# A change to a kernel

A Trainium2 kernel in Tile. Each change is traced through the code before it is run; then its result is given, and at the end why.

## The inputs

From the reference program:

~~~python
D_MODEL = 1024
BATCH = 1
SEQ = 256
DEPTH = 2
N_Q_HEADS = 8
N_KV_HEADS = 2
HEAD_DIM = 128
Q_GROUP = N_Q_HEADS // N_KV_HEADS
ATTN_WIDTH = N_Q_HEADS * HEAD_DIM
KV_WIDTH = N_KV_HEADS * HEAD_DIM
ROPE_AXIS_DIM = HEAD_DIM // 2
ROPE_THETA = 10000.0
GRID_W = 64
Q_BLOCK = 128
LRU_WIDTH = D_MODEL
LRU_BLOCKS = 8
LRU_BLOCK_W = LRU_WIDTH // LRU_BLOCKS
CONV_WIDTH = 4
CONV_PAD_LEFT = 2
CONV_PAD_RIGHT = 1
LRU_C = 8.0
N_BRANCHES = 2
IN_WIDTH = ATTN_WIDTH + 2 * KV_WIDTH + 2 * LRU_WIDTH + N_BRANCHES * D_MODEL
D_FF = 2816
N_EXPERTS = 8
TOP_K = 2
EXPERT_FF = 3584
N_DENSE = (DEPTH + 1) // 2
N_MOE = DEPTH // 2
N_MOD = 6
NORM_EPS = 1e-6
kernel_name = "hybrid_rglru_gqa_axialrope_moe_encoder"
~~~

The reference program's inputs, by name, type and shape:

~~~text
x: float32 [1, 256, 1024]
c: float32 [1, 1024]
w_mod: float32 [2, 1024, 6144]
b_mod: float32 [2, 6144]
w_in: float32 [2, 1024, 5632]
q_norm_gain: float32 [2, 128]
k_norm_gain: float32 [2, 128]
conv_w: float32 [2, 4, 1024]
conv_b: float32 [2, 1024]
lru_w_a: float32 [2, 2, 8, 128, 128]
lru_b_a: float32 [2, 2, 1024]
lru_w_x: float32 [2, 2, 8, 128, 128]
lru_b_x: float32 [2, 2, 1024]
lru_lambda: float32 [2, 2, 1024]
w_o_attn: float32 [2, 1024, 1024]
w_o_lru: float32 [2, 1024, 1024]
w_out: float32 [2, 1024, 1024]
ffn_w_gate: float32 [1, 1024, 2816]
ffn_w_up: float32 [1, 1024, 2816]
ffn_w_down: float32 [1, 2816, 1024]
router_w: float32 [1, 1024, 8]
router_b: float32 [1, 8]
moe_w_gate: float32 [1, 8, 1024, 3584]
moe_w_up: float32 [1, 8, 1024, 3584]
moe_w_down: float32 [1, 8, 3584, 1024]
final_gain: float32 [1024]
~~~

## The kernel

This version passes the check below. Parts that the changes do not touch are left out, as marked.

~~~python
import contextlib
import numpy as np
import concourse.bass as bass
import concourse.tile as tile
from concourse import mybir
from concourse.bass import ds
F32 = mybir.dt.float32
F32R = mybir.dt.float32r
I32 = mybir.dt.int32
U32 = mybir.dt.uint32
AF = mybir.ActivationFunctionType
OP = mybir.AluOpType
AX = mybir.AxisListType
T = 256
D = 1024
ND = D // 128
# ... lines 17 to 19 left out
E_FF = 3584
# ... lines 21 to 27 left out
_ID, _IOTA = 0, 128
NC_ = 256
def trunk(tc, a, out, dbg=None):
# ... lines 31 to 33 left out
    wts = ctx.enter_context(tc.tile_pool(name="wts", bufs=1))
# ... lines 35 to 37 left out
    V, S, PE, G = nc.vector, nc.scalar, nc.tensor, nc.gpsimd
# ... lines 39 to 50 left out
    def buf(tag, shape, dt=F32, name=None):
        return act.tile(list(shape), dt, name=name or tag, tag=tag, bufs=BUFS.get(tag, 1))
    def big(name, dt=F32, shape=(128, ND, T)):
        return buf("big", shape, dt, name)
    def pm(name, shape):
        return psp.tile(shape, F32, name=name, tag="m", bufs=4)
    def pd(name, shape):
        return psp.tile(shape, F32, name=name, tag="d", bufs=4)
    def axpy(m, r, w):
        V.scalar_tensor_tensor(out=m, in0=r, scalar=w, in1=m, op0=OP.mult, op1=OP.add)
    def load(src, tag, q=None, halves=False):
        r = slot(tag)
        for c in ((slice(0, 1024), slice(1024, 2048)) if halves else (slice(0, 2048),)):
            (q or nc.sync).dma_start(out=r[:, c], in_=src[:, c])
        return r
    def split_act(hi, lo, src):
        S.copy(hi, src)
        V.tensor_tensor(out=lo, in0=src, in1=hi.bitcast(F32), op=OP.subtract)
    class Unit:
# ... lines 70 to 73 left out
        def __init__(self, src, mm_hi, mm_lo, post=None):
            self.src, self.mm_hi, self.mm_lo, self.post = src, mm_hi, mm_lo, post
    ON_V, ON_G = [(V, 0, 2048)], [(G, 0, 2048)]
    BOTH = [(V, 0, 1408), (G, 1408, 2048)]
    HALVES = [(V, 0, 704), (G, 704, 1024), (V, 1024, 1728), (G, 1728, 2048)]
    class Run:
        def __init__(self, units, raw, wl, nxt=(), carry=((), {}, {}), engs=None, extra={}):
            self.units, self.tag, self.wl, self.nxt, self.engs, self.extra = units, raw, wl, nxt, engs or (ON_V,), extra
            self.la = len(SLOTS[wl]) - 1
            self.pe_at, self.ev_at, self.on, self.last_at = {}, {}, {}, {}
            self.raw, self.hi, self.lo = list(carry[0]), dict(carry[1]), dict(carry[2])
            self.i = 0
        def total(self):
            return len(self.units) + len(self.nxt)
        def carry(self):
            n = len(self.units)
            return (self.raw[n:],) + tuple({j - n: v for j, v in d.items() if j >= n} for d in (self.hi, self.lo))
        def at(self, u, pe=None, ev=None):
            if pe:
                self.pe_at.setdefault(u, []).append(pe)
            if ev:
                self.ev_at.setdefault(u, []).append(ev)
        def defer(self, pe=None, ev=None, d=1):
            self.at(self.i + d, pe, ev)
        def place(self, j):
            return j - sum(x < j for x in self.extra)
        def ahead(self, i):
            n = len(self.raw)
            while n in self.extra or self.place(n) < self.place(i + self.la + 1) + len(SLOTS[self.tag]):
                n += 1
            return n
        def loads(self, upto):
            while len(self.raw) < min(upto, self.total()):
                j, n = len(self.raw), len(self.units)
                src = self.units[j].src if j < n else self.nxt[j - n]
                if j in self.extra:
                    nc.sync.dma_start(out=self.extra[j], in_=src)
                    self.raw.append(self.extra[j])
                else:
                    self.raw.append(load(src, self.tag, halves=self.halves(j)))
        def halves(self, j):
            return j < len(self.units) and self.units[j].halves
        def make_hi(self, j):
            if j < self.total() and j not in self.hi:
                self.hi[j] = slot("wh")
                for c in ((slice(0, 1024), slice(1024, 2048)) if self.halves(j) else (slice(0, 2048),)):
                    S.copy(self.hi[j][:, c], self.raw[j][:, c])
        def make_lo(self, j):
            if j < self.total() and j not in self.lo:
                self.lo[j] = slot(self.wl)
                for eng, c0, c1 in self.on.get(j, HALVES if self.halves(j) else self.engs[j % len(self.engs)]):
                    eng.tensor_tensor(out=self.lo[j][:, c0:c1], in0=self.raw[j][:, c0:c1],
                                      in1=self.hi[j][:, c0:c1].bitcast(F32), op=OP.subtract)
# ... lines 127 to 132 left out
        def go(self, upto=None):
            upto = len(self.units) if upto is None else upto
            while self.i < upto:
# ... lines 136 to 149 left out
                for f in self.pe_at.pop(i, []):
# ... lines 151 to 154 left out
                for f in self.ev_at.pop(i, []) + self.last_at.pop(i, []):
# ... lines 156 to 161 left out
    xT = act.tile([128, ND, T], F32, name="xT", tag="xT", bufs=1)
# ... lines 163 to 167 left out
    ident = con[:, _ID:_ID + 128]
    iota = con[:, _IOTA:_IOTA + 128]
    crow = act.tile([128, D], F32, name="crow", tag="row", bufs=1)
    modc = [cst.tile([128, 48], F32, name=f"modc{l}") for l in range(2)]
    class Mod:
        def __init__(self, l, i):
            self.l, self.i = l, i
            self.c = modc[l][:, 4 * i:4 * i + 4]
            self.r = [None, None]
        def load1(self, hv, q=None, tag="mod", halves=False):
            self.r[hv] = load(a["w_mod"][self.l, self.i, hv], tag, q, halves)
        def cols(self, j):
            return self.r[j // 2][:, (j % 2) * D:(j % 2 + 1) * D], self.c[:, j:j + 1]
        def sum(self, j):
            r, c = self.cols(j)
            V.scalar_tensor_tensor(out=r, in0=r, scalar=1.0, in1=crow, op0=OP.mult, op1=OP.mult, accum_out=c)
        def mul(self, j):
            r, c = self.cols(j)
            G.tensor_tensor(out=r, in0=r, in1=crow, op=OP.mult)
        def add(self, j):
            r, c = self.cols(j)
# ... lines 189 to 196 left out
    def mod_task(run, u0, m, n, tag="mod"):
        run.at(u0 - 1, ev=lambda: m.load1(0, G, tag))
        if tag != "mod1":
            run.at(u0 - 1, ev=lambda: m.load1(1, G, tag))
# ... lines 201 to 203 left out
        if tag == "mod1":
            run.at(u0 + 2, ev=lambda: m.load1(1, G, tag))
# ... lines 206 to 210 left out
    def rsqrt(y, x, scale, eng=V, tag="rq"):
        n = x.shape[1]
        m = buf(tag + "m", [128, 8])[:, 0:n]
        u = buf(tag + "u", [128, 8])[:, 0:n]
        V.tensor_scalar(m, x, scale, EPS, op0=OP.mult, op1=OP.add)
        yi = y.bitcast(I32)
        V.tensor_scalar(yi, m.bitcast(I32), 1, None, op0=OP.logical_shift_right)
        V.tensor_scalar(yi, yi, -1.0, float(0x5f3759df), op0=OP.mult, op1=OP.add)
        for _ in range(3):
# ... lines 220 to 227 left out
    class Norm:
        def __init__(self, bank=pd, rw=None):
            self.p, self.bank, self.rw, self.begun = None, bank, rw, False
        def square(self, f):
            sq = buf("t1k", [128, T], name="sq")
            S.activation(sq, xT[:, f, :], AF.Square)
            return sq
        def pair(self, f):
            sq = buf("t2k", [128, 2, T], name="sq2")
            S.activation(sq, xT[:, f:f + 2, :], AF.Square)
            return sq
        def mm(self, o, lhsT, rhs, last):
            if self.p is None:
                self.p = self.bank("ssq", [128, 9, 2])
            PE.matmul(o(self.p), lhsT, rhs, start=not self.begun, stop=last, skip_group_check=True)
            self.begun = True
        def sums(self, sq, last=False):
# ... lines 245 to 262 left out
        def scale(self, bank):
            self.root()
            dg = buf("t1k", [128, 2, 128], name="dg")
            V.tensor_tensor(out=dg, in0=ident[:, None, :].to_broadcast([128, 2, 128]),
                            in1=self.rs[:, :, None].to_broadcast([128, 2, 128]), op=OP.mult)
            self.rb = bank("rb", [128, T])
            PE.matmul(self.rb, ones, dg.rearrange("p t n -> p (t n)"), start=True, stop=True)
        def split(self, l, sh, sc):
            self.hh, self.hl = big("hh", F32R), big("hl", F32R)
            self.part(l, sh, sc, range(ND), 9)()
            return self.hh, self.hl
        def part(self, l, sh, sc, fs, late=4, room=None):
            prev = []
            def low():
                f, h = prev.pop(0)
# ... lines 278 to 282 left out
            for f in fs:
                if room is None and f % 2 == 0:
                    two = buf("t2k", [128, 2, T], name="h")
                h = room[:, f, :] if room is not None else two[:, f % 2, :]
# ... lines 287 to 293 left out
    def unit_T(src, x, use, last=False, new=False):
        st = {}
        kw = dict(skip_group_check=True)
        def part(fs, w, parts, first):
            w = w.rearrange("p (k f) -> p k f", k=ND)
            for k in range(ND):
                for f in fs:
                    for v, xv in enumerate(parts):
                        PE.matmul(st["p"][f][:, 0, :], w[:, k, f * 128:(f + 1) * 128], xv[:, k, :],
                                  start=(f == fs[0] and k == 0 and v == 0 and first), stop=(not first and k == ND - 1), **kw)
        def mm_hi(w):
            st["w"] = w
            if last:
                st["p"] = [pm("gt", [128, 1, T]), pm("gt", [128, 1, T])]
            else:
                p = pm("gt", [128, 2, T])
# ... lines 310 to 328 left out
    def units_tok(src, x, use):
        st = {}
        def half(hv):
            def go(w, parts, first, last):
                for kk in range(4):
                    for t in range(2):
                        for v, xv in enumerate(parts):
                            PE.matmul(st["p"][t], xv[:, 4 * hv + kk, t * 128:(t + 1) * 128], w[:, kk * 512:(kk + 1) * 512],
                                      start=(first and kk == 0 and v == 0), stop=(last and kk == 3))
            def mm_hi(w):
                if hv == 0:
                    st["p"] = [pm("gk", [128, 512]) for _ in range(2)]
# ... lines 341 to 346 left out
    def mixer(l, nrm, run, U):
# ... lines 348 to 350 left out
        units = run.units
        def h():
            return M["hh"], M["hl"]
        def tiny():
            lam = vec[:, vb + _LAM:vb + _LAM + 16]
            sp = buf("rt", [128, 6, 16], name="sp")
# ... lines 357 to 375 left out
        def tables():
            cs = buf("t2k", [128, 2, 256], name="cs")
            gn = buf("t1k", [128, 2, 128], name="gn")
# ... lines 379 to 382 left out
            for g in range(2):
                for t in range(2):
                    ts = slice(t * 128, (t + 1) * 128)
# ... lines 386 to 391 left out
        def use_xr(b):
            def use(p):
                if b == 0:
                    M["xc"] = buf("big2", [128, ND, T], name="xc")
                xr = buf("t1k", [128, T], name="xr")
                S.copy(xr, p[:, 1, :])
# ... lines 398 to 407 left out
        def lru(hf, u_load, u_gate, u_root, u_scan):
# ... lines 409 to 412 left out
            def gate_pe(e, j):
                def go():
                    p = K["p", e, j] = pd("gate", [128, 2, T])
                    for g in range(2):
                        PE.matmul(p[:, g, :], K["w"][:, g, e, j, :], M["xc"][:, n0 + j, :], start=True, stop=True)
                return go
            def gate_ev(e, j):
                def go():
                    if j == 0:
                        tri = big("tri", F32, (128, 2, 4, T))
# ... lines 423 to 431 left out
                    if j == 3:
                        xc = M["xc"][:, n0:n0 + 4, :]
                        G.tensor_tensor(out=ti, in0=ti, in1=xc, op=OP.mult)
                        G.tensor_tensor(out=ti, in0=ti, in1=xc, op=OP.add)
# ... lines 436 to 441 left out
            def scan(e):
                def go():
                    tr, ti, la = K[e]
                    if hf == 0 and e == 0:
                        M["hs"] = big("hs")
# ... lines 447 to 454 left out
                    else:
                        V.tensor_tensor_scan(out=tr.rearrange("p n t -> p (n t)")[:, ::-1], data0=af[:, ::-1],
                                             data1=uf[:, ::-1], initial=0.0, op0=OP.mult, op1=OP.add)
                        G.tensor_tensor(out=hs, in0=hs, in1=tr, op=OP.add)
# ... lines 459 to 469 left out
        def rope(p, n, g, t, ss):
            sq = buf("t2k", [128, n, 128], name="qsq")
            o = buf("t2k", [128, n, 128], name="qr")
            u = buf("t2k", [128, n, 128], name="qu")
            ts = slice(t * 128, (t + 1) * 128)
# ... lines 475 to 480 left out
            V.tensor_tensor(out=o, in0=p3, in1=tab[:, g, 0, ts][:, None, :].to_broadcast([128, n, 128]), op=OP.mult)
            for s in range(2):
                V.tensor_tensor(out=u5[:, :, :, s, :], in0=p5[:, :, :, 1 - s, :],
                                in1=s4[:, :, s, :][:, None, :, :].to_broadcast([128, n, 2, 32]), op=OP.mult)
            G.tensor_tensor(out=o, in0=o, in1=u, op=OP.add)
            V.tensor_reduce(out=ss, in_=sq, axis=AX.X, op=OP.add)
            return o
        def use_kv(p):
# ... lines 489 to 493 left out
            for t in range(2):
                os.append(rope(p[t][:, 0:256], 2, 1, t, sm[:, 2 * t:2 * t + 2]))
                S.copy(M["vt"][:, t, :], p[t][:, 256:512])
            rk = buf("rsk", [128, 4])
            rsqrt(rk, sm, 1.0 / 128, G, "rp")
            for t in range(2):
                G.tensor_tensor(out=os[t], in0=os[t], in1=rk[:, 2 * t:2 * t + 2][:, :, None].to_broadcast([128, 2, 128]), op=OP.mult)
            def pe():
                M["kp"] = pd("kTp", [128, 2, T])
                for t in range(2):
                    for g in range(2):
                        PE.transpose(M["kp"][:, g, t * 128:(t + 1) * 128], os[t][:, g, :], ident)
            run.defer(pe, lambda: S.copy(M["kT"], M["kp"]), d=2)
        def use_q(c):
            def use(p):
                if c == 0:
                    M["qT"] = big("qT")
                sq = buf("smq", [128, 2, 4])
                def one(t):
                    o = rope(p[t], 4, 0, t, sq[:, t, :])
                    P = {}
                    def pe():
                        P["p"] = pd("qTp", [128, 4, 128])
                        for j in range(4):
                            PE.transpose(P["p"][:, j, :], o[:, j, :], ident)
                    def ev():
                        S.copy(M["qT"][:, 4 * c:4 * c + 4, t * 128:(t + 1) * 128], P["p"])
                        if t == 1:
                            r = M["rq", c] = buf("rsq", [128, 8])
                            rsqrt(r, sq.rearrange("p t h -> p (t h)"), 1.0 / 128, G, "rp")
                            G.tensor_scalar(r, r, 128.0 ** -0.5, None, op0=OP.mult)
                    run.defer(pe, ev, d=2)
                one(0)
                run.defer(ev=lambda: one(1))
            return use
        def heads(h0, u):
# ... lines 530 to 532 left out
            def scores():
                for n in hs:
                    H["s", n] = pd("score", [128, 2, T])
                    for t in range(2):
                        PE.matmul(H["s", n][:, t, :], M["qT"][:, h0 + n, t * 128:(t + 1) * 128], M["kT"][:, g, :],
                                  start=True, stop=True)
            def softmax():
                sc = buf("sc", [128, 3, 2, 2])
                rq = M["rq", c].rearrange("p (t h) -> p t h", t=2)[:, :, h0 % 4:h0 % 4 + 2]
                for n in hs:
                    V.tensor_reduce(out=sc[:, 0, :, n], in_=H["s", n], axis=AX.X, op=OP.max)
                V.scalar_tensor_tensor(out=sc[:, 1], in0=sc[:, 0], scalar=-1.0, in1=rq, op0=OP.mult, op1=OP.mult)
                for n in hs:
                    pr = H["p", n] = buf("t2k", [128, 2, T], name="pr")
# ... lines 547 to 553 left out
                G.tensor_tensor(out=p, in0=p, in1=sc[:, 2, :, 1:2].to_broadcast([128, 2, T]), op=OP.mult)
            def turn_pe():
                for n in hs:
                    H["t", n] = pm("prT", [128, 2, T])
                    for t in range(2):
                        for k in range(2):
                            PE.transpose(H["t", n][:, k, t * 128:(t + 1) * 128],
                                         H["p", n][:, t, k * 128:(k + 1) * 128], ident)
            def turn_ev():
                for n in hs:
                    H["pT", n] = buf("t2k", [128, 2, T], name="pT")
                    S.copy(H["pT", n], H["t", n])
            def values_pe():
                H["y"] = pd("yat", [128, 2, T])
                for n in hs:
                    for k in range(2):
                        PE.matmul(H["y"][:, n, :], M["vt"][:, k, g * 128:(g + 1) * 128], H["pT", n][:, k, :],
                                  start=(k == 0), stop=(k == 1))
            def values_ev():
                if h0 == 0:
                    M["ah"], M["al"] = big("ah", F32R), buf("big2", [128, ND, T], F32R, "al")
# ... lines 575 to 578 left out
        def use_gate(n, b):
            def use(p):
                if b == 0:
                    M[n] = big(n)
                S.activation(M[n][:, 2 * b:2 * b + 2, :], p, AF.Tanh, scale=0.5)
            return use
        def use_xg(b):
            def use(p):
                if b == 0:
                    M["yh"], M["yl"] = big("yh", F32R), big("yl", F32R)
                fs = slice(2 * b, 2 * b + 2)
                ge = buf("t2k", [128, 2, T], name="ge")
# ... lines 591 to 599 left out
        def use_oattn(b):
            def use(p):
                if b == 0:
                    M["mh"], M["ml"] = big("mh", F32R), big("ml", F32R)
                fs = slice(2 * b, 2 * b + 2)
# ... lines 605 to 609 left out
        n2 = Norm(rw=(lambda: R["rw"]) if l else None)
        def use_out(b):
            sq = [None, None]
            def one(p, j):
                f = 2 * b + j
                V.scalar_tensor_tensor(out=xT[:, f, :], in0=p, scalar=modcol(l, 2, f),
                                       in1=xT[:, f, :], op0=OP.mult, op1=OP.add)
# ... lines 617 to 623 left out
            def use(p):
                one(p[:, 0, :], 0)
                one(p[:, 1, :], 1)
# ... lines 627 to 629 left out
                else:
                    G.tensor_tensor(out=M["sq"], in0=M["sq"], in1=s2, op=OP.add)
                if b == 2:
                    G.tensor_tensor(out=M["sq"][:, 0, :], in0=M["sq"][:, 0, :], in1=M["sq"][:, 1, :], op=OP.add)
                run.defer(pe, d=0)
            def use_last(p, j):
                one(p[:, 0, :], j)
# ... lines 637 to 652 left out
        def pre():
            if l:
                nrm.scale(pd)
                nrm.split(1, 0, 1)
            M["hh"], M["hl"] = nrm.hh, nrm.hl
        units[U].pre = pre
# ... lines 659 to 677 left out
    def ffn(nrm, run, U):
        M = {}
        NB = D_FF // 256
        units = run.units
        n1 = Norm(pm)
# ... lines 683 to 688 left out
        def use_up(b):
            def use(p):
                sg = buf("t2k", [128, 2, T], name="sg")
                Ah, Al = (buf("t2k", [128, 2, T], F32R, "A" + v) for v in "hl")
# ... lines 693 to 695 left out
                M["A", b] = Ah, Al
            return use
        def unit_down(b):
            st = {}
            last = b == NB - 1
            def go(v, w, i, dt):
                PE.matmul(M["dac"][dt // 2][:, dt % 2, :], w[:, i * D + dt * 128:i * D + (dt + 1) * 128],
                          M["A", b][v][:, i, :], start=(v == 0 and not st.get("lo") and b == 0 and i == 0 and dt % 2 == 0),
                          stop=(last and i == 1 and bool(st.get("lo"))), skip_group_check=True)
            def mm_hi(w):
                if b == 0:
                    M["dac"] = [pd("dacc", [128, 2, T]) for _ in range(4)]
# ... lines 708 to 752 left out
        def pre():
            nrm.scale(pd)
            M["hh"], M["hl"] = nrm.split(0, 3, 4)
        units[U].pre = pre
# ... lines 757 to 759 left out
    NF = E_FF // 512
    PAIR = 12 * NF
    BLOCKS = NE // 2 * PAIR
    def steps_of(names):
        return [(t[0], t[1], int(t[2:]), b) for t in names for b in range(2 if t[1] == "i" else 1)]
    TOGETHER = ["Ai0", "Bi0"]
    for s_ in range(1, NF):
        TOGETHER += [f"Ai{s_}", f"Ad{s_ - 1}", f"Bi{s_}", f"Bd{s_ - 1}"]
    TOGETHER[-1:] = [f"Ad{NF - 1}", f"Bd{NF - 2}", f"Bd{NF - 1}"]
    TOGETHER = steps_of(TOGETHER)
    ALONE = ["Ai0"]
    for s_ in range(1, NF):
# ... lines 772 to 777 stand in the diff
    def in_order(g):
        X, *u = TOGETHER[g % PAIR // 2]
        return block(2 * (g // PAIR) + (X == "B"), *u, g % 2)
    def ring(g):
        return R["ring"][g % R["size"]]
    def fetch_moe(upto):
        while R["n"] < min(upto, BLOCKS):
            nc.sync.dma_start(out=ring(R["n"]), in_=in_order(R["n"]))
            R["n"] += 1
    def router_dve():
        rw = vec[:, _VR:_VR + 64].rearrange("p (k e) -> p k e", k=ND)
        t = buf("t1k", [128, 8, 8], name="rwt")
        c = buf("rwc", [128, 8])
        V.tensor_tensor(out=t.rearrange("p e k -> p k e"), in0=rw,
                        in1=modc[1][:, 24:32][:, :, None].to_broadcast([128, 8, 8]), op=OP.mult)
        V.tensor_reduce(out=c, in_=t, axis=AX.X, op=OP.add)
        V.tensor_tensor(out=rw, in0=rw, in1=modc[1][:, 32:40][:, :, None].to_broadcast([128, 8, 8]), op=OP.mult)
        R["rw"] = rw
        R["c"] = c
    def router_pe():
        R["p"] = pd("rbias", [128, 8])
        PE.matmul(R["p"], ones, R["c"], start=True, stop=True)
    def router_ev():
        R["b"] = buf("rb", [128, 8])
        V.tensor_tensor(out=R["b"], in0=R["p"], in1=rbrow, op=OP.add)
    def begin0():
        tri = buf("t1k", [128, 128], name="tri")
        nc.sync.dma_start(out=tri, in_=a["tri"])
# ... lines 806 to 811 stand in the diff
    def begin():
        R["ring"] += raws[:3] + [place3(F32)]
        fetch_moe(7)
    def begin2():
        R["acc"] = big("acc", F32, (128, 2, D))
        R["rows"] = {(t, 0): to_rows(t, 0) for t in range(2)}
        for t in range(2):
            V.tensor_copy(R["acc"][:, t, 0:512], R["rows"][t, 0])
    def to_rows(t, q):
        p = pm("rows", [128, 4, 128])
        for j in range(4):
            PE.transpose(p[:, j, :], xT[:, 4 * q + j, t * 128:(t + 1) * 128], ident)
        return p.rearrange("p a b -> p (a b)")
    def moe(nrm):
        tri, all1 = R["tri"][:, 0:128], R["tri"][:, 128:256]
        acc, th = R["acc"], big("th", F32, (128, 2, D))
        for t in range(2):
            R["rows"][t, 1] = to_rows(t, 1)
        for n in ("wh0", "wh1", "wh2", "wl0", "wl1"):
            R["ring"].append(wts.tile([128, 2048], F32, name=n + "r", tag=n, bufs=1))
        R["ring"] += [big("ring", F32, (128, 2048)) for _ in range(2)]
        R["ring"].append(buf("big2", [128, 2048], F32, "ring2"))
        assert len(R["ring"]) == R["size"]
        fetch_moe(R["size"])
        nrm.root()
        for q in range(2):
            for t in range(2):
                S.activation(th[:, t, q * 512:(q + 1) * 512], R["rows"][t, q], AF.Identity, scale=nrm.rs[:, t:t + 1])
        for t in range(2):
            S.copy(acc[:, t, 512:], R["rows"][t, 1])
        lg = buf("lg", [128, 2, 8])
        rt = buf("rt", [128, 2, 8, 8])
        mx, sel, cw, pos, m1, pos2 = (rt[:, :, j, :] for j in range(6))
# ... lines 845 to 847 left out
        def f1(t):
            V.scalar_tensor_tensor(out=lg[:, t, :], in0=nrm.p[:, 0:8, t], scalar=nrm.rs[:, t:t + 1], in1=R["b"],
# ... lines 850 to 856 left out
        def f5(t):
            V.tensor_scalar(sel[:, t, :], iota[:, 0:8], fx[:, t, 0:1], None, op0=OP.is_equal)
            V.tensor_scalar(m1[:, t, :], iota[:, 0:8], fx[:, t, 1:2], None, op0=OP.is_equal)
        tmr = R["tri"][:, 256:272].rearrange("p (t e) -> p t e", t=2)
# ... lines 861 to 865 left out
        pp = pd("posp", [128, 3, 8])
        PE.matmul(pp[:, 0, :], tri, tmr[:, 0, :], start=True, stop=True)
        PE.matmul(pp[:, 1, :], all1, tmr[:, 0, :], start=True, stop=False)
        PE.matmul(pp[:, 1, :], tri, tmr[:, 1, :], start=False, stop=True)
        PE.matmul(pp[:, 2, :], all1, tmr[:, 0, :], start=True, stop=False)
        PE.matmul(pp[:, 2, :], all1, tmr[:, 1, :], start=False, stop=True)
        V.tensor_tensor(out=pw[:, :, 1:2], in0=mx[:, :, 1:2], in1=mx[:, :, 0:1], op=OP.subtract)
        S.activation(pw[:, :, 1:2], pw[:, :, 1:2], AF.Exp)
        S.activation(buf("sqt", [128, 1]), eps, AF.Silu)
        ci = buf("ci", [128, 8], I32)
        V.scalar_tensor_tensor(out=pos, in0=pp[:, 0:2, :], scalar=1.0, in1=tmr.bitcast(F32), op0=OP.add, op1=OP.mult)
# ... lines 877 to 884 stand in the diff
                V.tensor_scalar(oh[:, t, :], iota, (pos2 if second else pos)[:, t, e:e + 1], None, op0=OP.is_equal)
            return oh
        def gather(oh, x, q):
            p = pm("gat", [128, 4, 128])
            for j in range(4):
                k = 4 * q + j
                for t in range(2):
                    PE.matmul(p[:, j, :], th[:, t, k * 128:(k + 1) * 128], oh[:, t, :], start=(t == 0), stop=(t == 1))
            def ev():
                for j in range(4):
# ... lines 895 to 903 left out
        class Flow:
            def __init__(self):
                self.units, self.pe_at, self.ev_at, self.i = [], {}, {}, 0
            def at(self, u, pe=None, ev=None):
                if pe:
                    self.pe_at.setdefault(u, []).append(pe)
                if ev:
                    self.ev_at.setdefault(u, []).append(ev)
            def defer(self, pe=None, ev=None, d=1):
                self.at(self.i + d, pe, ev)
            def gather(self, u, e, x, second=False):
                st = {}
                self.at(u, ev=lambda: st.update(o=pick(e, second)))
                for q in range(2):
                    self.at(u + 1 + q, lambda q=q: st.update({q: gather(st["o"], x, q)}), lambda q=q: st[q]())
            def go(self, raw):
                for i, u in enumerate(self.units):
                    self.i = i
                    u(raw(i))
                    for f in self.pe_at.pop(i, []) + self.ev_at.pop(i, []):
# ... lines 924 to 966 stand in the diff
                else:
                    self.flow.defer(pe, ev)
# ... lines 969 to 1008 stand in the diff
                    cc = slice(c * 512, (c + 1) * 512)
                    V.tensor_tensor(out=acc[:, t, cc], in0=acc[:, t, cc], in1=p[c], op=OP.add)
                    if self.e == NE - 1:
                        finish(t, c)
            def end(self):
                self.rows()
                p = [self.scatter(t, pm) for t in range(2)]
                for t in range(2):
                    self.add(t, p[t])
        fs = buf("fs", [128, 2, 2])
        fgrow = th[:, 0, :]
        def finish(t, c):
            cc = slice(c * 512, (c + 1) * 512)
            S.activation(buf("t2k", [128, 512], name="fsq"), acc[:, t, cc], AF.Square, accum_out=fs[:, t, c:c + 1])
            if c == 0:
                G.tensor_tensor(out=acc[:, t, cc], in0=acc[:, t, cc], in1=fgrow[:, cc], op=OP.mult)
        def gate_row(flow):
            dg = {}
            def diag(q):
                dg[q] = [buf("t1k", [128, 2, 128], name="dg") for _ in range(2)]
                for j in range(4):
                    V.tensor_scalar(dg[q][j // 2][:, j % 2, :], ident, modcol(1, 5, 4 * q + j), None, op0=OP.mult)
            def pe(q):
                if q == 0:
                    dg["p"] = pm("g2", [128, 4, 128])
                for j in range(4):
                    PE.matmul(dg["p"][64 * q:64 * q + 64, j, :], ones[:, 0:64], dg[q][j // 2][:, j % 2, :],
                              start=True, stop=True)
            for q in range(2):
# ... lines 1038 to 1051 stand in the diff
            if p + 1 < NE // 2:
                f.gather(12, 2 * p + 2, x_of(2 * p + 2))
                f.gather(18, 2 * p + 3, x_of(2 * p + 3))
            else:
                f.at(4, ev=lambda: nc.sync.dma_start(out=fgrow, in_=a["final_gain"][None, :].partition_broadcast(128)))
# ... lines 1057 to 1063 stand in the diff
                f.at(last + 1 + t, lambda t=t: st.update({t: A.scatter(t, pm)}), lambda t=t: A.add(t, st[t]))
            base, size = PAIR * p, R["size"]
            def raw(i):
                fetch_moe(base + 2 * i + size)
                return [ring(base + 2 * i + h) for h in range(2)]
            f.go(raw)
            fetch_moe(base + PAIR + size)
# ... lines 1071 to 1077 stand in the diff
                for q in range(2):
                    gather(o, xbig[:, e % 2], q)()
            f.at(ALONE.index(("A", "d", NF - 3, 0)), X.backs(0))
            st = {"n": 0}
            def raw(i):
                while st["n"] < min(2 * i + R["size"], 2 * len(ALONE)):
                    nc.sync.dma_start(out=ring(base + st["n"]), in_=block(e, *ALONE[st["n"] // 2][1:], st["n"] % 2))
                    st["n"] += 1
                return [ring(base + 2 * i + h) for h in range(2)]
            f.go(raw)
            X.end()
        def general(p, groups):
# ... lines 1090 to 1096 stand in the diff
            if p + 1 < NE // 2:
                for e in (2 * p + 2, 2 * p + 3):
                    o = pick(e)
                    for q in range(2):
                        gather(o, x_of(e), q)()
            else:
                nc.sync.dma_start(out=fgrow, in_=a["final_gain"][None, :].partition_broadcast(128))
# ... lines 1104 to 1133 stand in the diff
        V.tensor_scalar(pw[:, :, 0:1], pw[:, :, 1:2], 1.0, None, op0=OP.add)
        V.reciprocal(pw[:, :, 0:1], pw[:, :, 0:1])
        V.tensor_tensor(out=pw[:, :, 1:2], in0=pw[:, :, 1:2], in1=pw[:, :, 0:1], op=OP.mult)
        for t in range(2):
            V.tensor_scalar(cw[:, t, :], sel[:, t, :], pw[:, t, 0:1], None, op0=OP.mult)
            V.scalar_tensor_tensor(out=cw[:, t, :], in0=m1[:, t, :], scalar=pw[:, t, 1:2], in1=cw[:, t, :],
                                   op0=OP.mult, op1=OP.add)
        for p in range(NE // 2):
            n0 = R["n"]
# ... lines 1143 to 1159 stand in the diff
        fr.root(ss)
        for t in range(2):
            to = out[0, t * 128:(t + 1) * 128, :]
            S.activation(acc[:, t, 0:512], acc[:, t, 0:512], AF.Identity, scale=fr.rs[:, t:t + 1])
            nc.sync.dma_start(out=to[:, 0:512], in_=acc[:, t, 0:512])
            V.scalar_tensor_tensor(out=acc[:, t, 512:], in0=acc[:, t, 512:], scalar=fr.rs[:, t:t + 1], in1=fgrow[:, 512:],
                                   op0=OP.mult, op1=OP.mult)
            nc.sync.dma_start(out=to[:, 512:], in_=acc[:, t, 512:])
    nc.sync.dma_start(out=crow, in_=a["c"].partition_broadcast(128))
    start = [Mod(0, i) for i in range(4)]
# ... lines 1170 to 1174 left out
    n1 = Norm(pm)
# ... lines 1176 to 1179 left out
    for n, (u, k, tag) in enumerate(MODS):
        mod_task(run, u, Mod(0, 4 + n), k, tag)
    for n, (l, i) in enumerate([(0, 10), (0, 11), (1, 0), (1, 1), (1, 2), (1, 3), (1, 4), (1, 5)]):
        mod_task(run, MIX + 1 + 4 * n - (n == 7), Mod(l, i), 3)
    for n, (u, k, tag) in enumerate(MODS):
        mod_task(run, MIX + FFN + u, Mod(1, 6 + n), k, tag)
    n1.hh, n1.hl = big("hh", F32R), big("hl", F32R)
    c0, c1, c2, c3 = (start[i] for i in (0, 2, 1, 3))
# ... lines 1188 to 1195 left out
    for j in range(4):
        c0.sum(j)
# ... lines 1198 to 1200 left out
    run.units[0].halves = True
    run.loads(1)
    c0.done()
    c1.done()
    sq = big("sq")
    S.activation(sq, xT, AF.Square)
    G.tensor_tensor(out=sq[:, 0:4, :], in0=sq[:, 0:4, :], in1=sq[:, 4:8, :], op=OP.add)
# ... lines 1208 to 1213 left out
    n1.scale(pm)
# ... lines 1215 to 1223 left out
    run.on[0] = [(G, 0, 1024), (G, 1024, 2048)]
# ... lines 1225 to 1245 left out
def _by_cols(w):
    b = w.shape[:-2]
    w = w.reshape(b + (ND, 128, w.shape[-1] // 256, 256))
    return np.ascontiguousarray(np.moveaxis(w, -2, -4).swapaxes(-3, -2)).reshape(b + (-1, 128, 2048))
def _by_depth(w):
    b = w.shape[:-2]
    w = w.reshape(b + (2, 4, 128, w.shape[-1] // 512, 512))
    return np.ascontiguousarray(np.moveaxis(w, -2, -5).swapaxes(-3, -2)).reshape(b + (-1, 2, 128, 2048))
def _by_depth_n(w):
    b = w.shape[:-2]
    w = w.reshape(b + (-1, 4, 128, 2, 512))
    return np.ascontiguousarray(np.moveaxis(w, -2, -4).swapaxes(-3, -2)).reshape(b + (-1, 2, 128, 2048))
def _by_rows(w):
    b = w.shape[:-2]
    w = w.reshape(b + (w.shape[-2] // 256, 2, 128, D))
# ... lines 1261 to 1264 left out
def _layout(inputs):
# ... lines 1266 to 1285 left out
    arrays["vecs"] = np.concatenate(parts, axis=1)
# ... lines 1287 to 1292 left out
    pos = np.arange(T)
    inv = np.exp(np.float32(-np.log(10000.0)) * (np.float32(2.0) * np.arange(32, dtype=np.float32) / np.float32(64))).astype(np.float32)
    ang = np.stack([(pos // GRID_W).astype(np.float32)[:, None] * inv, (pos % GRID_W).astype(np.float32)[:, None] * inv], 1)
# ... lines 1296 to 1301 left out
def kernel(**inputs):
# ... lines 1303 to 1306 left out
    aps = {n: nc.dram_tensor(f"in_{n}_dram", v.shape, mybir.dt.from_np(v.dtype), kind="ExternalInput").ap()
# ... lines 1308 to 1313 left out
~~~

## The check

Each version is built for the chip and then run in the instruction-level simulator with its race detector on. The run must end, and the outputs must be finite and agree with the reference within bounds. A version can fail by a data race, a semaphore race, a deadlock, NaN or inf, wrong values, a read of memory that it has not written, or a refusal by the build. The simulator fills memory that was never written with NaN and refuses most reads of bytes that still belong to an earlier tile. Tile gives a tile its slot at its first write; tiles of one tag take their slots in the order in which the code first writes them, while other ready work may be reordered; a deadlock over slots is found when the kernel is built.

## Change 1, to the kernel above

~~~diff
--- before.py
+++ after.py
@@ -772,6 +772,8 @@
         ALONE += [f"Ai{s_}", f"Ad{s_ - 1}"]
     ALONE = steps_of(ALONE + [f"Ad{NF - 1}"])
     assert 2 * len(TOGETHER) == PAIR and 4 * len(ALONE) == PAIR
+    WAYS = [(2, 2), (3, 2), (4, 2), (5, 1), (6, 2)]
+    NW = len(WAYS)
     R = {"ring": [], "n": 0}
     def block(e, kind, s, b, i):
         return a[("moe_w_gate", "moe_w_up")[i]][e, 2 * s + b] if kind == "i" else a["moe_w_down"][e, s, i]
@@ -806,6 +808,12 @@
         R["tri"] = buf("t2k", [128, 272], F32R, name="trir")
         G.tensor_copy(R["tri"][:, 0:128], tri)
         G.tensor_copy(R["tri"][:, 128:256], ones)
+        wy = R["ways"] = buf("wy", [128, 3, NW + 1])
+        for i, (qa, qb) in enumerate(WAYS):
+            for j, v in enumerate((32.0 * qa, 32.0 * qb, float(i))):
+                G.memset(wy[:, j, i:i + 1], v)
+        for j, v in enumerate((512.0, 512.0, float(NW))):
+            G.memset(wy[:, j, NW:], v)
         R["ring"] += raws[4:]
         R["size"] = 15
         fetch_moe(3)
@@ -877,8 +885,9 @@
         V.tensor_scalar(pos, pos, -1.0, None, op0=OP.add)
         xs = [big("xs", F32, (128, 2, ND, 128)) for _ in range(2)]
         xbig = act.tile([128, 2, ND, 128], F32, name="xbig", tag="xT", bufs=1)
-        Sw = big("Sw", F32, (128, 4, 2, 128))
-        g2h = act.tile([128, 512], F32, name="g2h", tag="row", bufs=1)
+        Sw = big("Sw", F32, (128, 8, 2, 128))
+        g2 = act.tile([128, 768], F32, name="g2h", tag="row", bufs=1)
+        g2h, g2q = g2[:, 0:512], g2[:, 512:768]
         def pick(e, second=False):
             oh = buf("t1k", [128, 2, 128], name="oh")
             for t in range(2):
@@ -924,43 +933,55 @@
                         f()
                 assert not self.pe_at and not self.ev_at
         class Expert:
-            def __init__(self, e, n, flow):
-                self.e, self.n, self.flow = e, n, flow
+            def __init__(self, e, q, flow):
+                self.e, self.flow = e, flow
+                self.size = [64] * (q // 2) + [32] * (q % 2)
+                self.n = len(self.size)
                 self.E, self.A, self.Y = {}, {}, None
             def x(self, g, k):
                 x = x_of(self.e) if g < 2 else xbig[:, self.e % 2]
-                return x[:, k, g % 2 * 64:g % 2 * 64 + 64]
+                return x[:, k, g % 2 * 64:g % 2 * 64 + self.size[g]]
+            def cols(self, g):
+                return 8 * self.size[g]
+            def places(self, g):
+                z, n = self.size[g], self.cols(g)
+                return [(slice(z * i, z * i + z), i * n // 512, slice(i * n % 512, i * n % 512 + n)) for i in range(128 // z)]
             def unit(self, kind, s, b):
                 return (lambda raw: self.unit_in(s, b, raw)) if kind == "i" else lambda raw: self.unit_down(s, b, raw)
             def unit_in(self, s, b, raw):
                 w = [r.rearrange("p (k f) -> p k f", k=4) for r in raw]
                 if b == 0:
-                    self.E[s] = [pm("egu", [128, 512]) for _ in range(self.n)]
+                    self.E[s] = [pm("egu", [128, self.cols(g)]) for g in range(self.n)]
                 for kk in range(4):
                     k = 4 * b + kk
                     for g in range(self.n):
-                        for m in range(2):
-                            PE.matmul(self.E[s][g][64 * m:64 * m + 64, :], self.x(g, k), w[m][:, kk, :],
+                        for h, m, cc in self.places(g):
+                            PE.matmul(self.E[s][g][h, :], self.x(g, k), w[m][:, kk, cc],
                                       start=(k == 0), stop=(k == ND - 1))
                 if b == 1:
                     self.flow.defer(ev=lambda: self.silu(s), d=0)
             def silu(self, s):
                 As, pt = [], []
-                for E in self.E.pop(s):
-                    A = buf("t2k", [64, 512], name="A")
+                for g, E in enumerate(self.E.pop(s)):
+                    A = buf("t2k", [64, self.cols(g)], name="A")
                     S.activation(A, E[0:64, :], AF.Silu)
                     V.tensor_tensor(out=A, in0=A, in1=E[64:128, :], op=OP.mult)
                     As.append(A)
                 at = self.A[s] = buf("t4k", [128, self.n, 4, 64], name="AT")
                 def pe():
                     for A in As:
-                        p = pm("aT", [128, 4, 64])
-                        for j in range(4):
+                        nj = A.shape[1] // 128
+                        p = pm("aT", [128, nj, 64])
+                        for j in range(nj):
                             PE.transpose(p[:, j, :], A[:, j * 128:(j + 1) * 128], ident[0:64, 0:64])
                         pt.append(p)
                 def ev():
                     for g, p in enumerate(pt):
-                        S.copy(at[:, g], p)
+                        if self.size[g] == 64:
+                            S.copy(at[:, g], p)
+                        else:
+                            S.copy(at[:, g, :, 0:32].rearrange("p (h j) s -> p j h s", h=2),
+                                   p.rearrange("p j (h s) -> p j h s", h=2))
                 if self.n > 3:
                     pe()
                     ev()
@@ -969,40 +990,50 @@
             def unit_down(self, s, b, raw):
                 w = [r.rearrange("p (j n) -> p j n", j=4) for r in raw]
                 if s == 0:
-                    self.Y = [pd("Y", [128, 512]) for _ in range(self.n)]
+                    self.Y = [pd("Y", [128, self.cols(g)]) for g in range(self.n)]
                 for j in range(4):
                     for g in range(self.n):
-                        for c in range(2):
-                            PE.matmul(self.Y[g][64 * c:64 * c + 64, :], self.A[s][:, g, j, :], w[c][:, j, :],
+                        for h, c, cc in self.places(g):
+                            PE.matmul(self.Y[g][h, :], self.A[s][:, g, j, 0:self.size[g]], w[c][:, j, cc],
                                       start=(s == 0 and j == 0), stop=(s == NF - 1 and j == 3))
             def backs(self, place):
                 self.place = place
-                pt = []
+                e = self.e
+                def one(g, to, view):
+                    z, c0 = self.size[g], g % 2 * 64
+                    ow = buf("t1k", [128, 2, 2, 64], name="ow")
+                    for t in range(2):
+                        o = ow[:, t]
+                        if z == 32:
+                            V.memset(ow[:, t], 0.0)
+                            o = ow[:, t].rearrange("p c (v s) -> p c v s", v=2)[:, :, view]
+                        V.tensor_scalar(o, iota[:, c0:c0 + z][:, None, :].to_broadcast([128, 2, z]),
+                                        (pos2 if g > 1 else pos)[:, t, e:e + 1], cw[:, t, e:e + 1],
+                                        op0=OP.is_equal, op1=OP.mult)
+                    p = pm("owT", [128, 2, 128])
+                    for t in range(2):
+                        PE.transpose(p[:, t, :], ow[:, t].rearrange("p r s -> p (r s)"), ident)
+                    S.copy(Sw[:, to], p)
                 def pe():
-                    for g in range(self.n):
-                        ow = buf("t1k", [128, 2, 2, 64], name="ow")
-                        c0, e = g % 2 * 64, self.e
-                        for t in range(2):
-                            V.tensor_scalar(ow[:, t], iota[:, c0:c0 + 64][:, None, :].to_broadcast([128, 2, 64]),
-                                            (pos2 if g > 1 else pos)[:, t, e:e + 1], cw[:, t, e:e + 1],
-                                            op0=OP.is_equal, op1=OP.mult)
-                        p = pm("owT", [128, 2, 128])
-                        for t in range(2):
-                            PE.transpose(p[:, t, :], ow[:, t].rearrange("p r s -> p (r s)"), ident)
-                        S.copy(Sw[:, place + g], p)
+                    for g, z in enumerate(self.size):
+                        for v in range(64 // z):
+                            one(g, place + g + v, v)
                 return pe
             def rows(self):
                 self.ys = []
-                for Y in self.Y:
-                    ys = buf("t2k", [128, 512], name="ys")
-                    V.tensor_tensor(out=ys, in0=Y, in1=g2h, op=OP.mult)
+                for g, Y in enumerate(self.Y):
+                    ys = buf("t2k", [128, self.cols(g)], name="ys")
+                    V.tensor_tensor(out=ys, in0=Y, in1=g2h if self.size[g] == 64 else g2q, op=OP.mult)
                     self.ys.append(ys)
             def scatter(self, t, bank):
                 p = [bank("sct", [128, 512]) for _ in range(2)]
                 for g, ys in enumerate(self.ys):
-                    for c in range(2):
-                        h = slice(64 * c, 64 * c + 64)
-                        PE.matmul(p[c], Sw[h, self.place + g, t, :], ys[h, :], start=(g == 0), stop=(g == self.n - 1))
+                    nv = 64 // self.size[g]
+                    for v in range(nv):
+                        for c in range(2):
+                            h, n = slice(64 * c, 64 * c + 64), 512 // nv
+                            PE.matmul(p[c][:, v * n:v * n + n], Sw[h, self.place + g + v, t, :], ys[h, :], start=(g == 0),
+                                      stop=(g == self.n - 1 and (g == 0 or v == nv - 1)))
                 return p
             def add(self, t, p):
                 for c in range(2):
@@ -1038,14 +1069,17 @@
                 flow.at(4 + 3 * q, ev=lambda q=q: diag(q))
                 flow.at(5 + 3 * q, lambda q=q: pe(q))
             flow.at(8, ev=lambda: S.copy(g2h, dg["p"].rearrange("p a b -> p (a b)")))
-        def together(p, n):
+            for q in range(4):
+                flow.at(9, ev=lambda q=q: G.dma_start(out=g2q[32 * q:32 * q + 32, :],
+                                                      in_=g2h[64 * (q // 2):64 * (q // 2) + 32, q % 2 * 256:q % 2 * 256 + 256]))
+        def together(p, qa, qb):
             f = Flow()
-            X = {"A": Expert(2 * p, n, f), "B": Expert(2 * p + 1, 1, f)}
+            X = {"A": Expert(2 * p, qa, f), "B": Expert(2 * p + 1, qb, f)}
             f.units = [X[x].unit(kind, s, b) for x, kind, s, b in TOGETHER]
             if p == 0:
                 f.gather(0, 1, x_of(1))
                 gate_row(f)
-            if n > 2:
+            if qa > 4:
                 o = pick(2 * p, True)
                 for q in range(2):
                     gather(o, xbig[:, 0], q)()
@@ -1057,7 +1091,7 @@
                 f.at(PAIR // 2 - 2, ev=lambda: S.activation(buf("sqt", [128, 1]), eps, AF.Sqrt))
             last = max(i for i, u in enumerate(TOGETHER) if u[0] == "A")
             f.at(TOGETHER.index(("A", "d", NF - 3, 0)), X["A"].backs(0))
-            f.at(TOGETHER.index(("B", "d", NF - 3, 0)), X["B"].backs(n))
+            f.at(TOGETHER.index(("B", "d", NF - 3, 0)), X["B"].backs(4))
             A, st = X["A"], {}
             f.at(last, ev=A.rows)
             for t in range(2):
@@ -1071,7 +1105,7 @@
             X["B"].end()
         def alone(e, n, base):
             f = Flow()
-            X = Expert(e, n, f)
+            X = Expert(e, 2 * n, f)
             f.units = [X.unit(kind, s, b) for _, kind, s, b in ALONE]
             if n > 2:
                 o = pick(e, True)
@@ -1090,7 +1124,7 @@
             base = PAIR * p
             if p == 0:
                 f = Flow()
-                f.units = [lambda raw: None] * 9
+                f.units = [lambda raw: None] * 10
                 f.gather(0, 1, x_of(1))
                 gate_row(f)
                 f.go(lambda i: None)
@@ -1104,30 +1138,33 @@
                 S.activation(buf("sqt", [128, 1]), eps, AF.Sqrt)
             for i in range(2):
                 e = 2 * p + i
-                with tc.If(groups[i] > (13 if i == 0 else 1)) as many:
+                with tc.If(groups[i] > (NW + 1 if i == 0 else 1)) as many:
                     alone(e, 4, base + 42 * i)
                 with many.Else():
-                    with tc.If(groups[i] > (12 if i == 0 else 0)) as two:
+                    with tc.If(groups[i] > (NW if i == 0 else 0)) as two:
                         alone(e, 2, base + 42 * i)
                     with two.Else():
                         alone(e, 1, base + 42 * i)
             R["n"] = base + PAIR
             fetch_moe(base + PAIR + R["size"])
-        gr = rt[:, 0, 6:8, 0:4]
         pc = pp[:, 2, :].rearrange("p (e two) -> p two e", two=2)
+        gr = rt[:, 0, 6, :].rearrange("p (two e) -> p two e", two=2)
+        wn = buf("wn", [128, 2, 4, NW + 1])
         for i in range(2):
-            V.tensor_scalar(gr[:, i, :], pc[:, i, :], 64.0, None, op0=OP.is_gt)
-            for c in (128.0, 192.0):
-                V.scalar_tensor_tensor(out=gr[:, i, :], in0=pc[:, i, :], scalar=c, in1=gr[:, i, :], op0=OP.is_gt, op1=OP.add)
-        way = rt[:, 1, 6, 0:4]
-        V.scalar_tensor_tensor(out=way, in0=gr[:, 1, :], scalar=3.0, in1=gr[:, 0, :], op0=OP.mult, op1=OP.add)
-        V.tensor_scalar(way, way, 3.0, 4.0, op0=OP.min, op1=OP.mult)
+            V.tensor_tensor(out=wn[:, i], in0=pc[:, i, :][:, :, None].to_broadcast([128, 4, NW + 1]),
+                            in1=R["ways"][:, i, :][:, None, :].to_broadcast([128, 4, NW + 1]), op=OP.is_gt)
+        V.tensor_tensor(out=wn[:, 0], in0=wn[:, 0], in1=wn[:, 1], op=OP.max)
+        V.scalar_tensor_tensor(out=wn[:, 0], in0=wn[:, 0], scalar=100.0,
+                               in1=R["ways"][:, 2, :][:, None, :].to_broadcast([128, 4, NW + 1]), op0=OP.mult, op1=OP.add)
+        V.tensor_scalar(gr, pc, 64.0, None, op0=OP.is_gt)
+        V.scalar_tensor_tensor(out=gr, in0=pc, scalar=128.0, in1=gr, op0=OP.is_gt, op1=OP.add)
+        V.tensor_tensor(out=wn[:, 0, :, NW], in0=wn[:, 0, :, NW], in1=gr[:, 0, :], op=OP.add)
         cv = ci.rearrange("p (e two) -> p two e", two=2)
-        V.tensor_tensor(out=cv[:, 0, :], in0=way, in1=gr[:, 0, :], op=OP.add)
+        V.tensor_reduce(out=cv[:, 0, :], in_=wn[:, 0], axis=AX.X, op=OP.min)
         V.tensor_copy(cv[:, 1, :], gr[:, 1, :])
         oh0 = pick(0)
         evs = [gather(oh0, x_of(0), q) for q in range(2)]
-        cnt = nc.values_load_multi_w_load_instructions(ci[0:1, :], min_val=0, max_val=16)[1]
+        cnt = nc.values_load_multi_w_load_instructions(ci[0:1, :], min_val=0, max_val=NW + 2)[1]
         for f in evs:
             f()
         V.tensor_scalar(pos2, pos, -128.0, None, op0=OP.add)
@@ -1143,17 +1180,19 @@
             def branch(f, *args):
                 R["n"] = n0
                 f(p, *args)
-            way_p = cnt[2 * p]
-            with tc.If(way_p > 3) as more:
-                with tc.If(way_p > 7) as yet:
-                    with tc.If(way_p > 11) as other:
+            def choose(w0, w1):
+                if w1 - w0 == 1:
+                    if w0 == NW:
                         branch(general, cnt[2 * p:2 * p + 2])
-                    with other.Else():
-                        branch(together, 3)
-                with yet.Else():
-                    branch(together, 2)
-            with more.Else():
-                branch(together, 1)
+                    else:
+                        branch(together, *WAYS[w0])
+                    return
+                mid = (w0 + w1) // 2
+                with tc.If(cnt[2 * p] > mid - 1) as more:
+                    choose(mid, w1)
+                with more.Else():
+                    choose(w0, mid)
+            choose(0, NW + 1)
         fr = Norm()
         ss = buf("rs", [128, 2])
         V.tensor_tensor(out=ss, in0=fs[:, :, 0], in1=fs[:, :, 1], op=OP.add)
~~~

### Trace

1. The hunks, in order.
- `WAYS`, `NW = 5`: Python constants.
- `begin0`: new tag `wy` [128,3,6], filled by `G.memset`.
- `Sw` grows to (128,8,2,128), tag `big`; `g2` [128,768], tag `row`, split into `g2h` and `g2q`.
- `Expert`: groups of 64 or 32 rows; `places`; `egu`, `aT` (tag m), `A` (t2k), `AT` (t4k).
- `unit_down`, `backs`, `rows`, `scatter`: `Y` (tag d), `ow`, `owT`, `Sw` places, `sct` flags.
- `gate_row`: four `G.dma_start` into `g2q` at unit 9; `together(p, qa, qb)`.
- B's `backs` place becomes 4.
- `alone` passes `2 * n`.
- `general` runs 10 empty units.
- Thresholds in `general`; new tag `wn`; `gr`; `tensor_reduce` into `ci`; `max_val` 7.
- `choose`: nested `tc.If` over six branches.

2. Space. `Sw` is 8·2·128·4 = 8192 B, equal to the default `big` (8·256·4). `g2` is 3072 B, under `crow`'s 4096 B. `wy` is 72 B and `wn` 192 B. The pool total rests on lines left out and cannot be formed; growth is small.

3. Way selection. `wy` rows: A limits 64, 96, 128, 160, 192, 512; B limits 64, 64, 64, 32, 64, 512; index 0..5. All 18 elements are written in `begin0`. Each column becomes 100·(overflow) + index, and column 5 gains `gr[:, 0]` (0..2).
- Counts (60,60) give way 0.
- (90,50): 100, 1, … give 1.
- (150,40): columns 0 to 3 overflow, so 4, which is (6,2).
- (150,30) gives 3, with 160 and 32 places.
- (70,70): only column 5 fits, 5+1 = 6.
The largest value is 7 = `NW + 2`. In `general`, `> 6` picks four groups and `> 5` two, matching `gr` 2 and 1. `choose(0,6)` splits at 3, then `choose(0,3)` at 1 and `choose(3,6)` at 4, then 2 and 5: each leaf receives its own value, and 5..7 reach `general`. Each new VectorE instruction has at most one PSUM tensor input, `pc`. The min over small whole numbers converts exactly to int32. The builder's dtype checks on `tensor_reduce` are not printed.

4. `places` for z = 64: n = 512, i = 0,1 give partitions 0:64 and 64:128, m = 0,1, columns 0:512, the old loop exactly. For z = 32: n = 256, partitions 0/32/64/96, m = 0,0,1,1, columns 0:256, 256:512, 0:256, 256:512. Do four open groups in one bank clear each other's bits? The Trainium skill, "PSUM — Partial Sum Buffer", states that `first_mm` clears bank × written quadrants and that groups in different quadrants are independent. Each i owns one quadrant and gets `start=(k == 0)`; all four use 128 rows, so they are column tiles, which may share a bank. Is output partition 96 legal? The Trainium skill, "TensorE: Matmul & The Clock Gate", lists tile positions 0/32/64/96 and a measured 4×4 packing; its quadrant-3 warning concerns the `xbus_sel` table, a field it places on trn1 matmuls. By that page the operand is legal.

5. `silu`, 32 rows. `E[0:64]` is gate as (half h, slot s), `E[64:128]` is up in the same order, so the product pairs like with like in `A` [64,256]. `nj = 2`; `p[:, j, h*32+s]` holds feature h·256 + j·128 + partition, which is chunk 2h+j. The copy target `"p (h j) s -> p j h s"` puts it at chunk 2h+j. Columns 32:64 of `at[:, g]` stay unwritten; `unit_down` reads `0:self.size[g]` only.

6. `unit_down` and `rows`. `Y` partition 32(2c+v)+s holds output columns c·512 + v·256 + n. `g2q[32q:32q+32]` copies `g2h` rows from 64(q//2), columns (q%2)·256; `g2h` partitions 64c.. hold gate columns 512c.., so q = 2c+v matches. The copy into `g2h` is at unit 8, the DMAs at unit 9, and the first read in `A.rows` at `last`. `TOGETHER` by hand: Ad4 at 30, Bd4 at 33, Ad6 at 39, 42 units in all. Tile draws the read-after-write waits for these DMAs. Every p = 0 branch calls `gate_row`, and `general` has unit 9 now, so its closing assert holds and `g2q` is written on each path.

7. `backs`. For z = 32, `ow[:, t]` is zeroed, then `[:, :, view]` [128,2,32] is written, both on VectorE with Tile's dependency; all of `ow` is defined before the transpose. `c0` is 64 for q = 3, g = 1 (positions 64..95, as in `x`), and 0 with `pos2` for q = 5, g = 2, from `xbig`, gathered because `qa > 4`. Places used by A: q=2: 0; q=3: 0,1,2; q=4: 0,1; q=5: 0,1,2,3; q=6: 0,1,2. B uses 4, or 4,5 for q = 1; `alone` uses up to 3. The 32 group is always last, so `g + v` meets no later group. All indices are below 8 and `scatter` reads the same ones.

8. `scatter`.
- q = 3: g = 0 writes 512 columns with start, setting all bits. g = 1, v = 0 adds on 0:256 and v = 1 on 256:512, with stop on the latter. `Sw[h, place+g+v]` is zero on the other 32 rows, so only the right quarter of `ys` contributes.
- q = 1: both v have start and stop. The second start clears bits over the bank but not data, and no later matmul accumulates there; `add` reads both halves after both are written.
- The row tiles c = 0,1 write `p[0]` and `p[1]`, separate live tiles and so separate banks.

9. Slots. Tag d: A has at most 3 groups (q = 5, 6), B has 1, so 4 `Y` tiles in 4 slots, the peak of the old `together, 3`; `posp` has its last read before the branches. Tag m: 3 `egu` are freed by `silu` at unit 29. At unit 30 the `backs` function, registered first, runs before the deferred `aT` transposes; each of its four `owT` tiles is copied out at once and waits on nothing later, and each `ow` is freed by its own transposes. No slot is held across a wait on later code.

10. Weighing. No wrong index, unwritten read or slot cycle was found. What remains rests on unseen behaviour: acceptance of a matmul output at partition 96, the int32 reduce output, and SBUF headroom, each of which would be a refusal at build, and the accumulation-group check on the 256-column `sct` matmuls. The riskiest new access is `PE.matmul(self.E[s][g][h, :], ...)` at `h = 96:128`, closed for values by one quadrant per i with `start=(k == 0)`. The forecast is a pass, with a build refusal the main alternative.

Verdict before the run: it passes the check (chance of passing: 64 in 100).

### Result

The version passed the check. It also gave the right result on a Trainium2 chip.

## Why change 1 passed

A near version failed with a data race:

~~~text
PsumBankConflict: PSUM bank conflict (core 0): PE WRITE(sct_25552) and the earlier PE WRITE(sct_25552) both use PSUM bank 2, partitions 0-31, and nothing orders them: the earlier instruction is PE instruction #6116 and engine PE is only synchronized with PE instructions through #6101. PSUM collision: two Tensor Engine matmuls from different row tiles (stationary operands at SBUF partitions 0 and 32, tiling mode 32x128) write the same PSUM bank quadrant (partitions 0-127 and 0-127) without ordering. The PE array runs different row tiles of one tiling mode concurrently; on trn2 this is NRT error 1004 (PSUM_COLLISION) at 4 or more fp32 columns per matmul and silently wrong sums at 1-2 columns.
[cut]
~~~

From that version to this one:

~~~diff
--- before.py
+++ after.py
@@ -886,5 +886,5 @@
         xs = [big("xs", F32, (128, 2, ND, 128)) for _ in range(2)]
         xbig = act.tile([128, 2, ND, 128], F32, name="xbig", tag="xT", bufs=1)
-        Sw = big("Sw", F32, (128, 4, 2, 128))
+        Sw = big("Sw", F32, (128, 8, 2, 128))
         g2 = act.tile([128, 768], F32, name="g2h", tag="row", bufs=1)
         g2h, g2q = g2[:, 0:512], g2[:, 512:768]
@@ -999,18 +999,24 @@
             def backs(self, place):
                 self.place = place
-                pt = []
+                e = self.e
+                def one(g, to, view):
+                    z, c0 = self.size[g], g % 2 * 64
+                    ow = buf("t1k", [128, 2, 2, 64], name="ow")
+                    for t in range(2):
+                        o = ow[:, t]
+                        if z == 32:
+                            V.memset(ow[:, t], 0.0)
+                            o = ow[:, t].rearrange("p c (v s) -> p c v s", v=2)[:, :, view]
+                        V.tensor_scalar(o, iota[:, c0:c0 + z][:, None, :].to_broadcast([128, 2, z]),
+                                        (pos2 if g > 1 else pos)[:, t, e:e + 1], cw[:, t, e:e + 1],
+                                        op0=OP.is_equal, op1=OP.mult)
+                    p = pm("owT", [128, 2, 128])
+                    for t in range(2):
+                        PE.transpose(p[:, t, :], ow[:, t].rearrange("p r s -> p (r s)"), ident)
+                    S.copy(Sw[:, to], p)
                 def pe():
-                    for g in range(self.n):
-                        z = self.size[g]
-                        ow = buf("t1k", [128, 2, 128 // z, z], name="ow")
-                        c0, e = g % 2 * 64, self.e
-                        for t in range(2):
-                            V.tensor_scalar(ow[:, t], iota[:, c0:c0 + z][:, None, :].to_broadcast([128, 128 // z, z]),
-                                            (pos2 if g > 1 else pos)[:, t, e:e + 1], cw[:, t, e:e + 1],
-                                            op0=OP.is_equal, op1=OP.mult)
-                        p = pm("owT", [128, 2, 128])
-                        for t in range(2):
-                            PE.transpose(p[:, t, :], ow[:, t].rearrange("p r s -> p (r s)"), ident)
-                        S.copy(Sw[:, place + g], p)
+                    for g, z in enumerate(self.size):
+                        for v in range(64 // z):
+                            one(g, place + g + v, v)
                 return pe
             def rows(self):
@@ -1023,7 +1029,10 @@
                 p = [bank("sct", [128, 512]) for _ in range(2)]
                 for g, ys in enumerate(self.ys):
-                    for h, c, cc in self.places(g):
-                        PE.matmul(p[c][:, cc], Sw[h, self.place + g, t, :], ys[h, :], start=(g == 0),
-                                  stop=(g == self.n - 1 and (g == 0 or cc.stop == 512)))
+                    nv = 64 // self.size[g]
+                    for v in range(nv):
+                        for c in range(2):
+                            h, n = slice(64 * c, 64 * c + 64), 512 // nv
+                            PE.matmul(p[c][:, v * n:v * n + n], Sw[h, self.place + g + v, t, :], ys[h, :], start=(g == 0),
+                                      stop=(g == self.n - 1 and (g == 0 or v == nv - 1)))
                 return p
             def add(self, t, p):
@@ -1083,5 +1092,5 @@
             last = max(i for i, u in enumerate(TOGETHER) if u[0] == "A")
             f.at(TOGETHER.index(("A", "d", NF - 3, 0)), X["A"].backs(0))
-            f.at(TOGETHER.index(("B", "d", NF - 3, 0)), X["B"].backs(X["A"].n))
+            f.at(TOGETHER.index(("B", "d", NF - 3, 0)), X["B"].backs(4))
             A, st = X["A"], {}
             f.at(last, ev=A.rows)
~~~

The fragile place is `scatter` for a 32-row group, where `ys` holds four 32-partition blocks, two for each `sct` bank. The Trainium skill, "PSUM — Partial Sum Buffer", states that TensorE writes from different row tiles of one tiling mode must not reach one bank × quadrant at once.

The near version looped `for h, c, cc in self.places(g)`: for z = 32, `h = 0:32` and `h = 32:64` both have c = 0, so `Sw[h, ...]` from partitions 0 and 32 wrote `p[0]`. That matches the message: two PE writes of `sct_25552`, "stationary operands at SBUF partitions 0 and 32, tiling mode 32x128".

The passing version sets `h, n = slice(64 * c, 64 * c + 64), 512 // nv`. Bank `p[c]` then receives 64-row matmuls from one start partition, 64c, and the two row tiles use separate tiles. The 32-row choice moves into the data: `V.memset(ow[:, t], 0.0)` zeroes the other 32 rows, so only block 2c+v of `ys` contributes. A 32-row group then needs two `Sw` places, so A can use places 0 to 3, B moves to `backs(4)` and `Sw` has 8. The chip run gave the right result; the near version's race, met with the same way selection, shows that some pair took a way with a 32-row group, (3, 2) or (5, 1); the branch of each pair is not shown.

The trace in hindsight. The forecast was right. Step 8 decided it: row tiles c = 0,1 write `p[0]` and `p[1]`, and `Sw[h, place+g+v]` is zero on the other 32 rows. Step 10 named the partition-96 output as the riskiest access; the near version failed in `scatter` instead. Step 2 left the space total unformed, step 3 rested on unprinted dtype checks, and step 9 took the peak of tag d without the left-out lines. The build settles partition 96, the int32 reduce output, SBUF space and slot cycles, since it covers all six branches; values are settled just for the branches the inputs took.

To carry over. When a change shrinks a matmul's contraction to 32 or 64 partitions, list for each PSUM tile the start partition of every stationary operand that writes it; two start partitions of one tiling mode writing the same quadrants of one bank need separate tiles, one common start partition as in this fix, or a wait or an explicit drain between them.
